# A change to a kernel

A Trainium2 kernel in raw Bass. Each change is traced through the code before it is run; then its result is given, and at the end why.

## The inputs

From the reference program:

~~~python
D_MODEL = 1024
BATCH = 1
SEQ = 256
DEPTH = 1
CTX_LEN = 256
GRID_W = 64
EPS = 1e-6
ML_WIDTH = D_MODEL // 2
ML_HEADS = 4
ML_HEAD_DIM = ML_WIDTH // ML_HEADS
ML_CHUNK = 128
GLA_WIDTH = D_MODEL - ML_WIDTH
GLA_HEADS = 4
GLA_DV = GLA_WIDTH // GLA_HEADS
GLA_KEY_WIDTH = GLA_WIDTH // 2
GLA_DK = GLA_KEY_WIDTH // GLA_HEADS
GLA_RANK = 16
GLA_TAU = 16.0
GLA_CHUNK = 64
CONV_W = 3
MIX_WIDTH = ML_WIDTH + GLA_WIDTH
PROJ_WIDTHS = (ML_WIDTH, ML_WIDTH, ML_WIDTH, ML_WIDTH, 4 * ML_HEADS,
               GLA_KEY_WIDTH, GLA_KEY_WIDTH, GLA_WIDTH, GLA_WIDTH, 2 * GLA_RANK)
P_TOTAL = sum(PROJ_WIDTHS)
PEER_HEADS = 8
PEER_NKEYS = 128
PEER_EXPERTS = PEER_NKEYS * PEER_NKEYS
PEER_TOPK = 16
PEER_QDIM = 256
PEER_BLOCK = 128
DEPTH_2 = 2
HEAD_DIM = 64
ROPE_THETA = 10000.0
ATTN_SCALE = HEAD_DIM ** -0.5
Q_BLOCK = 128
ATT_WIDTH = D_MODEL // 2
ATT_HEADS = ATT_WIDTH // HEAD_DIM
ATT_KV_HEADS = ATT_HEADS // 4
ATT_GROUP = ATT_HEADS // ATT_KV_HEADS
NA_WIDTH = D_MODEL // 4
def setup_inputs(seed=0):
    out = dict(first_inputs(seed))
    for name, value in second_inputs(seed + 1).items():
        if name != "x":
            out[name + "_2"] = value
    return out
def setup_inputs(seed=0):
    import zlib
    import numpy as np
    out = dict(_drawn_inputs(seed))
    spreads = {}
    factors = {'norm1_g': 7.104,
     'ml_norm_g': 28.588,
     'gla_alpha_b': 6.839,
     'gla_norm_g': 8.0,
     'norm2_g': 6.04,
     'norm_f_g': 2.727,
     'ctx_2': 3.488,
     'norm_gain_2': 8.0,
     'b_mod_2': 4.913,
     'att_q_gain_2': 8.0,
     'att_k_gain_2': 8.0,
     'pool_scale_2': 8.0,
     'na_q_gain_2': 8.0,
     'na_k_gain_2': 8.0,
     'na_rpb_2': 26.56}
    for name, (base, spread) in spreads.items():
        noise = np.random.default_rng([zlib.crc32(name.encode()), seed]).standard_normal(out[name].shape)
        drawn = base * np.exp(spread * noise) if base else spread * noise
        out[name] = jnp.asarray(drawn.astype(out[name].dtype))
    for name, factor in factors.items():
        out[name] = (out[name] * factor).astype(out[name].dtype)
    return out
~~~

## The kernel

This version passes the check below. Parts that the changes do not touch are left out, as marked.

~~~python
from contextlib import ExitStack
import numpy as np
import concourse.bass as bass
from concourse import mybir
F32 = mybir.dt.float32
F32R = mybir.dt.float32r
U32 = mybir.dt.uint32
ACT = mybir.ActivationFunctionType
ALU = mybir.AluOpType
AX = mybir.AxisListType.X
P = 128
D = 1024
C = D // P
T = 256
NT = T // P
GRID = 64
EPS = 1e-6
WT = 2048
WC = WT // C
WSLOTS = 4
# ... lines 21 to 26 left out
HEADS = 4
# ... lines 28 to 35 left out
IN_TILES = ([(None, 48)] + [(MQ + i * WC, WC) for i in range(2)] + [(MK + i * WC, WC) for i in range(2)]
            + [(MV + i * WC, WC) for i in range(2)] + [(MO + i * WC, WC) for i in range(2)]
            + [(GQ, WC), (GK, WC)] + [(GV + i * WC, WC) for i in range(2)] + [(GR + i * WC, WC) for i in range(2)])
N_MOD1, N_IN, N_OUT, N_WQ = 6 * D // WC, len(IN_TILES), D // WC, 2048 // WC
# ... lines 40 to 43 left out
N_PRE = N_MOD1 + 2 * N_MOD2 + N_IN + N_OUT + N_WQ + 1
N_PEER = 64
IN2 = 2816
N_IN2 = IN2 // WC
N_TILES = N_PRE + 2 * N_PEER + 2 * (N_IN2 + N_OUT)
AQ, AK, AV, AG, BZ, BG, NQ, NK, NV, NG = 0, 512, 640, 768, 1280, 1536, 1792, 2048, 2304, 2560
# ... lines 50 to 55 left out
def attn_list(layer):
    return [(layer, src, kind, tt, h) for src in ((0, 1) if layer == 0 else (0,))
            for kind, heads in (("a", 8), ("n", 4)) for tt in range(NT) for h in range(heads)]
# ... lines 59 to 64 left out
def qk_pairs(layer, src):
    ps = [("aqT", h, AQ + 64 * h) for h in range(0, 8, 2)] + [("akT", 0, AK)]
    ps += [("nqT", h, NQ + 64 * h) for h in (0, 2)] + [("nkT", h, NK + 64 * h) for h in (0, 2)]
    if layer == 1 and src == 1:
        ps = [q for q in ps if q[0] in ("akT", "nkT")]
    return ps
def norm_groups(layer, src):
    gs = [(AQ, 8, "aq"), (AK, 2, "ak"), (NQ, 4, "nq"), (NK, 4, "nk")]
# ... lines 73 to 82 stand in the diff
    def add(self, name, n):
        self.at[name] = (self.n, n)
        self.n += n
    def __getitem__(self, name):
        o, n = self.at[name]
        return slice(o, o + n)
def layouts():
    a, b, c, v, r1, r2 = (Layout() for _ in range(6))
    for n, w in (("ident", P), ("ones", P), ("zero", P), ("iota", P)):
        a.add(n, w)
    for n, w in (("tri_ml", 2 * 256), ("tri_gla", 2 * P), ("sel", HEADS * P), ("reset", 2 * T), ("half", 2)):
        b.add(n, w)
    for n, w in (("cos", NT * 64), ("sin", NT * 64), ("namask", GRID)):
        c.add(n, w)
    for n, w in (("cond", 4 * C), ("bmod1", 48), ("bmod2", 48), ("norm1", C), ("norm2", C), ("normg2", 2 * C),
                 ("conv", 3 * C), ("alpha_b", 4), ("gate_b", 4)):
        v.add(n, w)
    for n, w in (("ml_g", 512), ("gla_g", 512)):
        r1.add(n, w)
    for layer in range(2):
# ... lines 103 to 106 left out
def constants():
    a, b, c, _, _, _ = layouts()
# ... lines 109 to 125 left out
    for tt in range(NT):
# ... lines 127 to 145 left out
def build(nc, W, CA, CB, CC, POOL, VEC, ROW1, NORMF, ROW2, LRW2, POOLW, X, CTX, CTX2, RPB, OUT):
    la, lb, lc, lv, lr1, lr2 = layouts()
    with ExitStack() as ctx:
# ... lines 149 to 151 left out
        def S(name):
            if name not in sems:
                sems[name] = ctx.enter_context(nc.semaphore(name))
            return sems[name]
# ... lines 156 to 160 left out
        ring = sb("ring", [P, WSLOTS, WT])
# ... lines 162 to 166 left out
        rs = sb("rs", [P, 6, 80])
        tiny = sb("tiny", [P, 6, 16])
        AR = 39000
        arena_at = nc.sbuf_base
        arena = sb("arena", [P, AR])
# ... lines 172 to 176 left out
        cursor = [0]
# ... lines 178 to 221 left out
        cursor[0] = base
# ... lines 223 to 236 left out
        cursor[0] = base
# ... lines 238 to 245 left out
        cursor[0] = 64 * T
# ... lines 247 to 259 left out
        cursor[0] = P * T
        peT = h2T
        def parts(name, at, *shape):
            return nc.alloc_sbuf_tensor_at(name, [P] + list(shape), F32R, offset=at)
        w_rest = parts("w_rest", ring_at, WSLOTS, WT)
        w_high = parts("w_high", arena_at + 4 * cursor[0], 2, HALF)
        dif = bump(2, 4, P)
        cursor[0] += 2 * HALF - 2 * 4 * P
        h2_high = parts("h2_high", arena_at + 4 * cursor[0], C, T)
        g_high = parts("g_high", arena_at + 4 * cursor[0], 2, 2, T)
        g_rest = parts("g_rest", arena_at + 4 * cursor[0] + 4096, 2, 2, T)
        oh = bump(2, 2, 4, P)
        h2_rest = parts("h2_rest", arena_at + 4 * cursor[0], C, T)
        selT = bump(3, T)
        cursor[0] += C * T - 3 * T
        assert cursor[0] <= AR
        cursor[0] = 0
        hT2, mixT3 = region(0, C, 2 * T), region(0, 2, C, T)
        in_rest = parts("in_rest", arena_at, 2 * C * T)
        in_high = parts("in_high", arena_at + 4 * 2 * C * T, 2 * C * T)
        aqT = bump(8, T)
        akT = bump(2, 2 * T)
        nqT = bump(4, T)
        assert cursor[0] == 2 * C * T
# ... lines 284 to 294 stand in the diff
        diag2 = region(cursor[0] - 2048, C, P)
        plT = bump(4, T)
        braw = bump(NT, HEADS, T)
        poolc = bump(NT, 4, T)
        row2 = bump(lr2.n)
        normf = bump(D)
# ... lines 301 to 306 stand in the diff
            u = units[key]
            eng.wait_ge(S("emptied_" + u["by"]), u["idx"] + 1)
        def take(eng, key):
            u = units[key]
            eng.wait_ge(S(u["sem"]), u["val"])
            return banks[u["bank"]]
        freed = {"dve": 0, "act": 0}
        def free(ins, key):
            u = units[key]
            assert freed[u["by"]] == u["idx"], (key, freed, u)
            freed[u["by"]] += 1
            ins.then_inc(S("emptied_" + u["by"]), 1)
        def w3(w):
            return w.rearrange("p (c n) -> p c n", c=C)
        block = ctx.enter_context(nc.Block())
        @block.tensor
        def _(pe):
# ... lines 324 to 342 left out
            def close_unit(ins, weights=False):
                u = units[opened[0]]
                opened[0] = None
                if weights:
                    u["sem"], u["val"] = "tile_used", tiles_n[0]
                    ins.then_inc(S("tile_used"), 1)
# ... lines 349 to 352 left out
            def weights():
# ... lines 354 to 360 left out
            def modulation(n=1):
                for _ in range(n):
# ... lines 363 to 368 left out
                    for k in range(2):
# ... lines 370 to 372 left out
                        if k == 0:
                            last.then_inc(S("tile_used"), 1)
# ... lines 375 to 385 left out
            def transposed(key, src_tiles, by):
                for cc in range(4):
                    bank = open_unit(key + (cc,), by)
                    for k in range(2):
                        for tt in range(NT):
                            last = pe.transpose(bank[:, k * T + tt * P:k * T + tt * P + P],
                                                src_tiles[tt][:, (2 * cc + k) * P:(2 * cc + k + 1) * P], ident)
                    close_unit(last)
# ... lines 394 to 403 left out
            for src in range(2):
                pe.wait_ge(S("xn_ready"), 2 * src + 2)
# ... lines 406 to 555 left out
            pe.wait_ge(S("xn_ready"), 6)
# ... lines 557 to 591 left out
            def experts(first, split, split_before):
                with pe.Fori(0, U_HALF) as it:
                    for k in range(WSLOTS):
# ... lines 595 to 611 left out
                        last.then_inc(S("tile_used"), 1)
# ... lines 613 to 634 left out
            with pe.Fori(0, N_PEER // WSLOTS) as it:
                for k in range(WSLOTS):
# ... lines 637 to 644 left out
                    last.then_inc(S("tile_used"), 1)
            tiles_n[0] = N_PRE + 2 * N_PEER
# ... lines 647 to 655 left out
            n_xn, n_attn, n_gap, parts_n = 6, 0, 0, 0
            hT_parts = [p.rearrange("p (c t) -> p c t", c=C) for p in (in_high[:, :], in_rest[:, :])]
            mT_parts = [[p.rearrange("p (s c t) -> p s c t", s=2, c=C)[:, src] for p in (in_high[:, :], in_rest[:, :])]
                        for src in range(2)]
            def weights_in_parts():
                n = tiles_n[0]
                m = n - N_PRE - 2 * N_PEER
# ... lines 663 to 691 stand in the diff
                        continue
                    for n, (buf, h, col) in enumerate(qk_pairs(layer, src)):
                        qk_transpose(layer, src, n, col)
                for n, (buf, h, col) in enumerate(qk_pairs(layer, 1)):
# ... lines 696 to 698 left out
                for part in range(1 if layer else 2):
                    mine = [a for a in todo if a[1] == part]
                    if part == 1:
                        for n, (buf, h, col) in enumerate(qk_pairs(layer, 1)):
                            if buf in ("aqT", "nqT"):
                                qk_transpose(layer, 1, n, col)
                    stored(pe, [k for k in order if k[0] == "qk" and units[k]["by"] == "act"][-1])
                    stored(pe, [k for k in order if k[0] == "qk" and units[k]["by"] == "dve"][-1])
                    if part == 0:
                        pe.wait_ge(S("bias_ready"), layer + 1)
                    def scores(a):
                        _, src, kind, tt, h = a
                        lo, n = (0, 512) if src == 0 else (T, T)
                        q, k = (aqT[0:64, h, :], akT[0:64, h // 4, :]) if kind == "a" else \
                               (nqT[0:64, h, :], nkT[0:64, h, :])
                        bank = open_unit(("s",) + a, "act")
                        biased = kind == "n" and src == 0
                        last = pe.matmul(bank[:, 0:n], lhsT=q[:, tt * P:(tt + 1) * P], rhs=k[:, lo:lo + n],
                                         start=True, stop=not biased)
                        if biased:
                            last = pe.matmul(bank[:, 0:T], lhsT=ident, rhs=bm[:, tt, h, :], start=False, stop=True)
                        close_unit(last)
                    scores(mine[0])
                    scores(mine[1])
                    for i, a in enumerate(mine):
                        _, src, kind, tt, h = a
                        nst = 4 if src == 0 else 2
                        bank = open_unit(("t",) + a, "dve")
                        stored(pe, ("s",) + a)
# ... lines 728 to 733 left out
                        stored(pe, ("t",) + a)
                        if h == 0 and n_gap >= 2:
                            pe.wait_ge(S("att_free"), n_gap - 1)
                        v0 = AV + (h // 4) * 64 if kind == "a" else NV + h * 64
                        for st in range(nst):
                            zt = st if src == 0 else 2 + st
# ... lines 740 to 746 left out
                    for gp in range(2):
                        bank = open_unit(("pl", layer, src, gp), "dve")
                        for k in range(2):
                            g = 2 * gp + k
                            for st in range(NT):
                                last = mm(bank[0:64, k * T:(k + 1) * T],
                                          z[:, 2 * src + st, BZ + g * 64:BZ + (g + 1) * 64],
# ... lines 754 to 756 left out
                    stored(pe, ("pl", layer, src, 1))
# ... lines 758 to 762 left out
                srcs = (0, 1) if layer == 0 else (0,)
                for src in srcs:
                    pe.wait_ge(S("diag_ready"), 2 + 2 * layer + src)
                    for half in range(2):
                        bank = open_unit(("gb", layer, src, half), "act")
# ... lines 768 to 778 stand in the diff
        def _(sp):
            def fetch(row, k):
                sp.dma_start(ring[:, k, :], W[row]).then_inc(S(f"tile_landed{k}"), 16)
            for k in range(WSLOTS):
                fetch(k, k)
            rounds = (N_TILES - WSLOTS) // WSLOTS
            with sp.Fori(0, rounds) as it:
                for k in range(WSLOTS):
                    row = sp.snap(it * WSLOTS + WSLOTS + k)
                    used = sp.snap(it * WSLOTS + k + 1)
                    sp.wait_ge(S("tile_used"), used)
                    fetch(row, k)
            for n in range(WSLOTS * (rounds + 1), N_TILES):
                sp.wait_ge(S("tile_used"), n - WSLOTS + 1)
# ... lines 793 to 797 left out
        def _(pool):
# ... lines 799 to 828 left out
            pool.dma_start(c2, CTX2.rearrange("b (t p) d -> p (b t) d", p=P)).then_inc(c2n, 16)
            pool.dma_start(poolc.rearrange("p a b c -> p (a b c)"), POOL).then_inc(c2n, 16)
            pool.dma_start(cC, CC).then_inc(c2n, 16)
            pool.dma_start(row2, ROW2.partition_broadcast(P)).then_inc(c2n, 16)
            for layer in range(2):
                pool.dma_start(plw[0:64, layer], POOLW[layer].rearrange("g i o -> i g o")).then_inc(c2n, 16)
# ... lines 835 to 841 stand in the diff
                    for tile in range(N_IN2):
                        weight_rest(tile)
                    pool.wait_ge(S("bias_ready"), 1)
                for qr in range(4):
                    for h in range(HEADS):
                        off = ((layer * HEADS + h) * 15 + 7 - qr) * 31 - 48
                        dst = braw[(qr % 2) * 64:(qr % 2) * 64 + 64, qr // 2, h, :]
                        pool.dma_start(dst.rearrange("p (r c) -> p r c", r=4),
                                       bass.AP(tensor=RPB.tensor, offset=off, ap=[[1, 64], [31, 4], [1, 64]])
                                       ).then_inc(S(f"rpb_loaded{layer}"), 16)
            for tile in range(N_IN2, 2 * (N_IN2 + N_OUT)):
                weight_rest(tile)
        @block.scalar
        def _(act):
            steps = [0]
            def link(ins):
                steps[0] += 1
                ins.then_inc(S("act_step"), 1)
                act.wait_ge(S("act_step"), steps[0])
            n_rsqrt = [0]
            def rsqrt(n):
                n_rsqrt[0] += 1
                act.wait_ge(S("ms_ready"), n_rsqrt[0])
                link(nc.scalar.activation(rs[:, 2, 0:n], rs[:, 1, 0:n], ACT.Ln))
                nc.scalar.activation(rs[:, 3, 0:n], rs[:, 2, 0:n], ACT.Exp, scale=-0.5).then_inc(S("r0_ready"), 1)
            n_ss = [0]
            def square_sums(tiles, junk):
                for i, t in enumerate(tiles):
                    if n_ss[0]:
                        act.wait_ge(S("ss_ready"), n_ss[0])
                    n_ss[0] += 1
                    nc.scalar.activation(junk, t, ACT.Square, accum_out=rs[:, 0, i:i + 1]
                                         ).then_inc(S("ss_ready"), 1)
# ... lines 875 to 883 left out
            nc.scalar.activation(condt[:, :, :].rearrange("p c v -> p (c v)"), vec[:, lv["cond"]], ACT.Exp,
                                 scale=-1.0).then_inc(S("cond_exp"), 1)
            square_sums([x[:, 0, :], x[:, 1, :], cx[:, 0, :], cx[:, 1, :]], sqj)
            rsqrt(4)
            def copy_out(key, dst, src=None, scale=None):
                bank = take(act, key)
                src = bank[:, :] if src is None else src(bank)
                if scale is None:
                    free(nc.scalar.copy(dst, src), key)
                else:
                    free(nc.scalar.mul(dst, src, scale), key)
            pair = lambda b: b[:, :].rearrange("p (a n) -> p a n", a=2)
# ... lines 896 to 932 left out
            nc.scalar.activation(em[0:HEADS], em[0:HEADS], ACT.Exp, scale=-1.0).then_inc(S("em_ready"), 1)
            stored(act, ("gr", 1))
            nc.scalar.activation(ogt, og, ACT.Exp, scale=-1.0).then_inc(S("og_exp"), 1)
# ... lines 936 to 958 left out
            nc.scalar.activation(lt, lt, ACT.Exp).then_inc(S("kdec_exp"), 1)
            nc.scalar.activation(eend, eend, ACT.Exp).then_inc(S("kdec_exp"), 1)
            modulation(MOD_LATER["kdn"])
            act.wait_ge(S("q_log"), 1)
            nc.scalar.activation(lt[:, :, :, T:2 * T], lt[:, :, :, 0:T], ACT.Exp, scale=-1.0).then_inc(S("q_exp"), 1)
            nc.scalar.activation(lt[:, :, :, 0:T], lt[:, :, :, 0:T], ACT.Exp).then_inc(S("q_exp"), 1)
            nc.scalar.activation(lbm[:, :, :, 0:T], lbm[:, :, :, 0:T], ACT.Exp).then_inc(S("q_exp"), 1)
# ... lines 966 to 982 left out
            nc.scalar.activation(h2_high[:, :, :], h2T[:, :, :], ACT.Copy).then_inc(S("h2_high_ready"), 1)
# ... lines 984 to 990 left out
            act.sem_inc(S("u_bank_free"), WSLOTS)
# ... lines 992 to 1001 left out
            def gelu(k, used, col):
                act.wait_ge(S("tile_used"), used)
# ... lines 1004 to 1019 left out
            for tt in range(NT):
                nc.scalar.activation(bests[:, tt], bests[:, tt], ACT.Exp).then_inc(S("smax_exp"), 1)
# ... lines 1022 to 1040 left out
            with act.Fori(0, N_PEER // WSLOTS) as it:
                for k in range(WSLOTS):
                    used = act.snap(it * WSLOTS + N_PRE + N_PEER + k - 1)
                    col = act.snap(it * (2 * WSLOTS) + 2 * k)
                    landed = act.snap(it * 16 + 16 * ((N_PRE + N_PEER) // WSLOTS + 1))
                    idx = [act.snap(it * (2 * WSLOTS) + N_SPLIT2 + 2 * k + a - 1) for a in range(2)]
                    act.wait_ge(S("tile_used"), used)
                    nc.scalar.activation(g_high[:, k % 2], GH[:, bass.ds(col, 2), :], ACT.Copy
# ... lines 1049 to 1051 left out
            square_sums([x[:, 0, :], x[:, 1, :]], z[:, 0, 0:D])
            rsqrt(2)
            n_attn, n_x = 0, 2
            def in_part(src, high):
                nc.scalar.activation(high, src, ACT.Copy).then_inc(S("in_high_ready"), 1)
            def weight_high(m):
# ... lines 1058 to 1093 stand in the diff
                        lo = src * T if buf in ("akT", "nkT") else 0
                        copy_out(("qk", layer, src, n), bufs[buf][0:64, h:h + 2, lo:lo + T],
                                 lambda b: b[0:64, :].rearrange("p (a t) -> p a t", a=2))
                for n, (buf, h, col) in enumerate(qk_pairs(layer, 0)):
                    qk_out(0, n, buf, h)
                for n, (buf, h, col) in enumerate(qk_pairs(layer, 1)):
# ... lines 1100 to 1102 left out
                for part in range(1 if layer else 2):
                    mine = [a for a in todo if a[1] == part]
                    if part == 1:
                        for n, (buf, h, col) in enumerate(qk_pairs(layer, 1)):
                            if buf in ("aqT", "nqT"):
                                qk_out(1, n, buf, h)
                    for i, a in enumerate(mine):
                        _, src, kind, tt, h = a
                        n = 512 if src == 0 else T
                        act.wait_ge(S("negmax_ready"), n_attn + i + 1)
                        if i >= 2:
                            take(act, ("t",) + mine[i - 2])
                        bank = take(act, ("s",) + a)
                        u = n_attn + i
                        g = attn_group(layer, src, kind, tt)
                        if h == 0 and g >= 2:
                            act.wait_ge(S("att_free"), g - 1)
                        free(nc.scalar.activation(pw[:, u % 2, 0:n], bank[:, 0:n], ACT.Exp,
# ... lines 1121 to 1126 stand in the diff
                        copy_out(("gb", layer, src, half), g2b[:, src, half * 512:(half + 1) * 512])
                    for cc in range(4):
                        copy_out(("mT", layer, src, cc), mixT3[:, src, 2 * cc:2 * cc + 2, :], pair)
# ... lines 1130 to 1136 stand in the diff
            steps = [0]
            def link(ins):
                steps[0] += 1
                ins.then_inc(S("dve_step"), 1)
                dve.wait_ge(S("dve_step"), steps[0])
            tt_, ts_, stt = nc.vector.tensor_tensor, nc.vector.tensor_scalar, nc.vector.scalar_tensor_tensor
            n_rsqrt = [0]
            def rsqrt(n, width):
                n_rsqrt[0] += 1
                ms, r, a = rs[:, 1, 0:n], rs[:, 3, 0:n], rs[:, 4, 0:n]
                ts_(ms, rs[:, 0, 0:n], 1.0 / width, EPS, ALU.mult, ALU.add).then_inc(S("ms_ready"), 1)
                dve.wait_ge(S("r0_ready"), n_rsqrt[0])
                link(tt_(a, r, r, ALU.mult))
                link(tt_(a, a, ms, ALU.mult))
                link(ts_(a, a, -0.5, 1.5, ALU.mult, ALU.add))
                link(tt_(r, r, a, ALU.mult))
            n_ss = [0]
            def norm_rows(tiles, outs):
                n_ss[0] += len(tiles)
                dve.wait_ge(S("ss_ready"), n_ss[0])
                rsqrt(len(tiles), D)
                for i, (t, o) in enumerate(zip(tiles, outs)):
                    ts_(o, t, rs[:, 3, i:i + 1], None, ALU.mult).then_inc(S("xn_ready"), 1)
            def bc(ap, shape, axis):
                return ap.unsqueeze(axis).to_broadcast(shape)
# ... lines 1162 to 1189 left out
            for d in range(2):
                for g in range(2):
                    bank = take(dve, ("gate", d, g))
                    o = lv["gate_b"].start + d * 2 + g
                    dst = (gi, gf)[g]
# ... lines 1195 to 1218 left out
            dve.sem_inc(S("conv_done"), 1)
# ... lines 1220 to 1242 left out
            dve.sem_inc(S("gate_rows_ready"), 1)
# ... lines 1244 to 1262 left out
            for h in range(HEADS):
# ... lines 1264 to 1266 left out
                for d in range(2):
# ... lines 1268 to 1272 left out
                    else:
# ... lines 1274 to 1277 left out
                        dve.sem_inc(S("P_ready"), 1)
                for d in range(2):
# ... lines 1280 to 1287 left out
                    for tt in range(NT):
                        dst = hcat[:, tt, h * P:(h + 1) * P]
# ... lines 1290 to 1296 left out
            dve.sem_inc(S("mlstm_done"), 1)
# ... lines 1298 to 1318 left out
            dve.sem_inc(S("kdec_log"), 1)
# ... lines 1320 to 1331 left out
            dve.sem_inc(S("q_log"), 1)
# ... lines 1333 to 1351 left out
            dve.sem_inc(S("gla_q_ready"), 1)
            for step in range(7):
                for d in range(2):
# ... lines 1355 to 1361 left out
                    for j in range(2):
                        for par in range(2):
                            pr, cols = slice(par * 64, par * 64 + 64), slice(par * P, par * P + P)
# ... lines 1365 to 1382 left out
            dve.sem_inc(S("hcat_ready"), 1)
# ... lines 1384 to 1391 left out
            dve.sem_inc(S("diag_ready"), 1)
            for tt in range(NT):
# ... lines 1394 to 1396 left out
                dve.sem_inc(S("sq_used"), 1)
# ... lines 1398 to 1403 left out
            dve.sem_inc(S("mix_ready"), 1)
            stored(dve, ("gbc", 1))
            def residual(key, dst, gate, i, tmp):
                bank = take(dve, key)
                cols = slice(i * WC, (i + 1) * WC)
# ... lines 1409 to 1414 left out
            dve.sem_inc(S("x_ready"), 1)
# ... lines 1416 to 1449 left out
            dve.sem_inc(S("smax_log"), 1)
# ... lines 1451 to 1456 left out
            dve.sem_inc(S("topk_done"), 1)
# ... lines 1458 to 1467 left out
            dve.wait_ge(S("tile_used"), N_PRE + N_PEER)
            link(nc.vector.tensor_copy(selT[:, 0:2, :].rearrange("p a t -> p (a t)"), banks[6][:, :]))
            link(nc.vector.tensor_copy(selT[:, 2, :], banks[7][:, 0:T]))
            dve.sem_inc(S("selT_stored"), 1)
            dve.wait_ge(S("u_bank_free"), WSLOTS + N_PEER)
            dve.sem_inc(S("w_bank_free"), 2)
# ... lines 1474 to 1502 left out
            dve.wait_ge(S("tile_used"), N_PRE + 2 * N_PEER)
# ... lines 1504 to 1506 left out
            dve.sem_inc(S("peT_ready"), 1)
            for tt in range(NT):
                for half in range(2):
                    bank = take(dve, ("pe", tt, half))
                    cols = slice(half * 512, (half + 1) * 512)
                    free(tt_(x[:, tt, cols], x[:, tt, cols], bank[:, :], ALU.add), ("pe", tt, half))
            stored(dve, ("pe", 1, 1))
            dve.sem_inc(S("x_ready"), 1)
            dve.wait_ge(S("ss_ready"), n_ss[0] + 2)
            n_ss[0] += 2
            rsqrt(2, D)
            dve.wait_ge(S("const2_loaded"), 16 * N_CONST2)
            for tt in range(NT):
                link(stt(out=x[:, tt, :], in0=x[:, tt, :], scalar=rs[:, 3, tt:tt + 1], in1=normf, op0=ALU.mult,
                         op1=ALU.mult))
            dve.sem_inc(S("x_ready"), 1)
            in_n = [0]
            def in_rests(whole, high, rest):
                in_n[0] += 1
                dve.wait_ge(S("in_high_ready"), in_n[0])
                tt_(rest, whole, high.bitcast(F32), ALU.subtract).then_inc(S("in_rest_ready"), 1)
            for layer in range(2):
                for g in (0, 1):
# ... lines 1530 to 1572 stand in the diff
                            sn = cC[:, lc["sin"].start + tt * 64:lc["sin"].start + tt * 64 + 64]
                            r0 = rt[:, 0, :].rearrange("p (h n) -> p h n", n=64)
                            link(tt_(r0, q, bc(cs, [P, 10, 64], 1), ALU.mult))
                            for hf in range(2):
                                for a in range(2):
                                    o, s = a * 32 + hf * 16, a * 32 + (1 - hf) * 16
                                    r1 = rt[:, 1, :].rearrange("p (h n) -> p h n", n=64)
                                    link(tt_(r1[:, :, o:o + 16], q[:, :, s:s + 16], bc(sn[:, o:o + 16], [P, 10, 16], 1),
                                             ALU.mult))
                            link(tt_(z[:, tt, 0:640], rt[:, 0, :], rt[:, 1, :], ALU.add))
                    dve.sem_inc(S("qk_ready"), 1)
                dve.wait_ge(S(f"rpb_loaded{layer}"), 16 * 16)
                for tt in range(NT):
                    for h in range(HEADS):
                        link(tt_(bm[:, tt, h, :].rearrange("p (r c) -> p r c", r=4),
# ... lines 1588 to 1602 stand in the diff
                        lo = src * T if buf in ("akT", "nkT") else 0
                        key = ("qk", layer, src, n)
                        bank = take(dve, key)
                        free(nc.vector.tensor_copy(bufs[buf][0:64, h:h + 2, lo:lo + T],
                                                   bank[0:64, :].rearrange("p (a t) -> p a t", a=2)), key)
                for n, (buf, h, col) in enumerate(qk_pairs(layer, 0)):
                    qk_out(0, n, buf, h)
                for n, (buf, h, col) in enumerate(qk_pairs(layer, 1)):
# ... lines 1611 to 1613 left out
                for part in range(1 if layer else 2):
                    mine = [a for a in todo if a[1] == part]
                    if part == 1:
                        for n, (buf, h, col) in enumerate(qk_pairs(layer, 1)):
                            if buf in ("aqT", "nqT"):
                                qk_out(1, n, buf, h)
                    def negmax(a):
                        u = attn_index(a)
                        n = 512 if a[1] == 0 else T
                        bank = take(dve, ("s",) + a)
                        i = u % 16
                        link(nc.vector.tensor_reduce(tiny[:, 0, i:i + 1], bank[:, 0:n], AX, ALU.max))
                        ts_(tiny[:, 1, i:i + 1], tiny[:, 0, i:i + 1], -1.0, None, ALU.mult
                            ).then_inc(S("negmax_ready"), 1)
                    negmax(mine[0])
                    negmax(mine[1])
                    for i, a in enumerate(mine):
                        _, src, kind, tt, h = a
                        nst = 4 if src == 0 else 2
                        bank = take(dve, ("t",) + a)
                        free(nc.vector.tensor_copy(pt[:, attn_index(a) % 2, 0:nst, :],
                                                   bank[:, 0:nst * P].rearrange("p (s t) -> p s t", s=nst)),
                             ("t",) + a)
                        if i + 2 < len(mine):
                            negmax(mine[i + 2])
                        if h == (7 if kind == "a" else 3):
                            g = attn_group(layer, src, kind, tt)
                            dve.wait_ge(S("att_filled"), g + 1)
                            hs = h + 1
                            zt, mo, gc = 2 * src + tt, (0 if kind == "a" else 768), (AG if kind == "a" else NG)
                            link(nc.vector.reciprocal(tiny[:, 4, 0:hs], tiny[:, 2 + g % 2, 0:hs]))
                            m = mix3[:, zt, mo:mo + hs * 64]
                            link(tt_(m.rearrange("p (h n) -> p h n", n=64),
                                     banks[6 + g % 2][:, 0:hs * 64].rearrange("p (h n) -> p h n", n=64),
                                     bc(tiny[:, 4, 0:hs], [P, hs, 64], 2), ALU.mult))
                            dve.sem_inc(S("att_free"), 1)
                            link(tt_(m, m, z[:, zt, gc:gc + hs * 64], ALU.mult))
                    src = part
                    for gp in range(2):
                        key = ("pl", layer, src, gp)
# ... lines 1654 to 1662 left out
                for src in srcs:
# ... lines 1664 to 1666 left out
                    dve.sem_inc(S("diag_ready"), 1)
                    dve.sem_inc(S("mix_ready"), 1)
# ... lines 1669 to 1677 left out
                if layer == 0:
                    dve.sem_inc(S("x_ready"), 1)
                else:
                    dve.sem_inc(S("x_final"), 1)
def weight_stream(i):
    def cols(w, starts):
        out = []
        for a in starts:
            t = w[:, a:a + WC]
            out.append(t.reshape(C, P, WC).transpose(1, 0, 2).reshape(P, WT))
        return out
    w_in = i["w_in"][0]
    small = np.concatenate([w_in[:, MG:MG + 16], w_in[:, GLR:GLR + 32], np.zeros((D, WC - 48), np.float32)], 1)
    mods = cols(i["w_mod"][0], range(0, 6 * D, WC))
    for l in range(2):
        mods += cols(i["w_mod_2"][l], range(0, 3 * D, WC))
    tiles = mods[:2 * MOD_FIRST] + cols(small, [0]) + cols(w_in, [a for a, _ in IN_TILES[1:]])
    tiles += mods[2 * MOD_FIRST:] + cols(i["w_out"][0], range(0, D, WC))
    tiles += cols(i["peer_wq"][0], range(0, 2048, WC))
    tiles.append(i["peer_keys"][0].transpose(3, 0, 1, 2).reshape(P, WT))
    u = i["peer_u"][0].reshape(P, N_PEER, 2, C, P).transpose(1, 4, 2, 3, 0).reshape(N_PEER, P, WT)
# ... lines 1699 to 1705 stand in the diff
    col = lambda a: np.asarray(a).reshape(-1, P).T
    v = np.zeros((P, lv.n), np.float32)
    cs = [i["c"], i["c_ctx"], i["c_2"], i["c_ctx_2"]]
    v[:, lv["cond"]] = np.stack([col(c) for c in cs], 2).reshape(P, 4 * C)
# ... lines 1710 to 1721 left out
def kernel(**inputs):
# ... lines 1723 to 1726 left out
    vec, row1, row2 = small_inputs(i)
    arrays = dict(W=weight_stream(i), CA=a, CB=b, CC=c, POOL=pool, VEC=vec, ROW1=row1,
                  NORMF=i["norm_f_g"][None], ROW2=row2, LRW2=i["gla_lr_w2"][0], POOLW=i["pool_w_2"],
                  X=i["x"], CTX=i["ctx"], CTX2=i["ctx_2"], RPB=i["na_rpb_2"][..., ::-1])
# ... lines 1731 to 1737 left out
~~~

## The check

Each version is built for the chip and then run in the instruction-level simulator with its race detector on. The run must end, and the outputs must be finite and agree with the reference within bounds. A version can fail by a data race, a semaphore race, a deadlock, NaN or inf, wrong values, a read of memory that it has not written, or a refusal by the build. The simulator fills memory that was never written with NaN and refuses most reads of bytes that still belong to an earlier tile.

## Change 1, to the kernel above

~~~diff
--- before.py
+++ after.py
@@ -73,10 +73,18 @@
     if layer == 1 and src == 1:
         gs = [g for g in gs if g[2] in ("ak", "nk")]
     return gs
+def norm_spans(layer, src):
+    gs = norm_groups(layer, src)
+    if len(gs) == 2:
+        return [(c, h, [(0, h, n)]) for c, h, n in gs]
+    return [(a[0], a[1] + b[1], [(0, a[1], a[2]), (a[1], b[1], b[2])]) for a, b in (gs[0:2], gs[2:4])]
 def n_norms(layer, src):
     return NT * sum(g[1] for g in norm_groups(layer, src))
+Z_ORDER = tuple(c // WC for c in (AQ, AQ + WC, AK, NQ, NK, NV, BZ, AG, AG + WC, BG, NG))
+Z_GATES = tuple(c // WC for c in (AG, AG + WC, BG, NG))
+Z_QK = 5
 def z_tiles(layer, src):
-    return (2, 8, 9) if layer == 1 and src == 1 else tuple(range(N_IN2))
+    return tuple(i for i in Z_ORDER if layer == 0 or src == 0 or i in (AK // WC, NK // WC, NV // WC))
 class Layout:
     def __init__(self):
         self.at, self.n = {}, 0
@@ -284,11 +292,13 @@
         nkT = bump(4, 2 * T)
         bm = bump(NT, HEADS, T)
         c2 = bump(NT, D)
+        wq_high = parts("wq_high", arena_at + 4 * cursor[0], 4, IN2)
         z = bump(4, IN2)
-        w2_high = parts("w2_high", arena_at + 4 * cursor[0], 2, WT)
+        wb_high = parts("wb_high", arena_at + 4 * cursor[0], WT)
         xn3 = bump(4, D)
         mix3 = xn3
         rt = bump(2, 640)
+        wa_high = parts("wa_high", arena_at + 4 * cursor[0], WT)
         ytmp2 = shaped(rt[:, 0, 0:512], (NT, WC))
         pw = bump(2, 512)
         pt = bump(2, 4, P)
@@ -301,6 +311,12 @@
         plw = bump(2, 4, 64)
         cC = bump(lc.n)
         g2b = bump(2, D)
+        def high_of(m):
+            i = m % (N_IN2 + N_OUT)
+            if i < N_IN2:
+                return (wb_high if i % 2 else wa_high)[:, :].rearrange("p (a n) -> p a n", a=4)
+            return (wb_high[:, :].rearrange("p (a n) -> p a n", a=4) if (i - N_IN2) % 2
+                    else wq_high[:, :, 0:2 * WC])
         units, order, emptied_n = {}, [], {"dve": 0, "act": 0}
         tiles_n, before_peer = [0], {}
         def stored(eng, key):
@@ -663,29 +679,35 @@
                 tiles_n[0] += 1
                 pe.wait_ge(S("w2_high_ready"), m + 1)
                 pe.wait_ge(S("w2_rest_ready"), m + 1)
-                return w3(w2_high[:, m % 2, :]), w3(w_rest[:, n % WSLOTS, :])
+                return high_of(m), w3(w_rest[:, n % WSLOTS, :])
             def rows_in_parts(key, h, cols, w, by, weights):
                 bank = open_unit(key, by)
                 for tt in range(NT):
                     at = slice(cols + tt * P, cols + tt * P + P)
                     for i, (hp, wp) in enumerate(((h[0], w[0]), (h[1], w[0]), (h[0], w[1]))):
                         for c in range(C):
-                            last = pe.matmul(bank[:, tt * WC:(tt + 1) * WC], lhsT=hp[:, c, at], rhs=wp[:, c, :],
+                            wc = wp[:, c, :] if i == 2 else wp[:, c // 2, c % 2 * WC:(c % 2 + 1) * WC]
+                            last = pe.matmul(bank[:, tt * WC:(tt + 1) * WC], lhsT=hp[:, c, at], rhs=wc,
                                              start=(i == 0 and c == 0), stop=(i == 2 and c == C - 1))
                 close_unit(last, weights)
             for layer in range(2):
-                for src in range(2):
-                    n_xn += 2
-                    pe.wait_ge(S("xn_ready"), n_xn)
-                    transposed(("hT2", layer, src), [xn3[:, 2 * src + tt, :] for tt in range(NT)], "dve")
-                parts_n += 8
-                pe.wait_ge(S("in_rest_ready"), parts_n)
-                for i in range(N_IN2):
+                n_xn += 2
+                pe.wait_ge(S("xn_ready"), n_xn)
+                transposed(("hT2", layer, 0), [xn3[:, tt, :] for tt in range(NT)], "dve")
+                pe.wait_ge(S("in_rest_ready"), parts_n + 4)
+                for pos, i in enumerate(Z_ORDER):
                     w = weights_in_parts()
                     two = i in z_tiles(layer, 1)
                     rows_in_parts(("z", layer, i, 0), hT_parts, 0, w, "act", weights=not two)
+                    if pos == 0:
+                        n_xn += 2
+                        pe.wait_ge(S("xn_ready"), n_xn)
+                        transposed(("hT2", layer, 1), [xn3[:, 2 + tt, :] for tt in range(NT)], "dve")
+                        parts_n += 8
+                        pe.wait_ge(S("in_rest_ready"), parts_n)
                     if two:
-                        rows_in_parts(("z", layer, i, 1), hT_parts, T, w, "dve", weights=True)
+                        rows_in_parts(("z", layer, i, 1), hT_parts, T, w, "act", weights=True)
+                stored(pe, ("z", layer, Z_ORDER[-1], 0 if layer else 1))
                 for src in range(2):
                     pe.wait_ge(S("qk_ready"), 2 * layer + src + 1)
                     if src == 1:
@@ -768,11 +790,12 @@
                         close_unit(mm(bank[:, :], ones, diag2[:, 4 * half:4 * half + 4, :]))
                     pe.wait_ge(S("mix_ready"), 2 + 2 * layer + src)
                     transposed(("mT", layer, src), [mix3[:, 2 * src + tt, :] for tt in range(NT)], "act")
-                parts_n += 4 * len(srcs)
-                pe.wait_ge(S("in_rest_ready"), parts_n)
                 for i in range(N_OUT):
                     w = weights_in_parts()
                     for src in srcs:
+                        if i == 0:
+                            parts_n += 4
+                            pe.wait_ge(S("in_rest_ready"), parts_n)
                         rows_in_parts(("y2", layer, i, src), mT_parts[src], 0, w, "dve", weights=(src == srcs[-1]))
             assert tiles_n[0] == N_TILES
         @block.sync
@@ -835,7 +858,8 @@
             def weight_rest(m):
                 k = (N_PRE + 2 * N_PEER + m) % WSLOTS
                 pool.wait_ge(S("w2_high_ready"), m + 1)
-                nc.gpsimd.tensor_tensor(w_rest[:, k, :], ring[:, k, :], w2_high[:, m % 2, :].bitcast(F32),
+                four = lambda t: t.rearrange("p (a n) -> p a n", a=4)
+                nc.gpsimd.tensor_tensor(four(w_rest[:, k, :]), four(ring[:, k, :]), high_of(m).bitcast(F32),
                                         ALU.subtract).then_inc(S("w2_rest_ready"), 1)
             for layer in range(2):
                 if layer == 1:
@@ -1058,36 +1082,40 @@
                 n = N_PRE + 2 * N_PEER + m
                 act.wait_ge(S(f"tile_landed{n % WSLOTS}"), 16 * (n // WSLOTS + 1))
                 act.wait_ge(S("tile_used"), n - 1)
-                nc.scalar.activation(w2_high[:, m % 2, :], ring[:, n % WSLOTS, :], ACT.Copy
+                nc.scalar.activation(high_of(m), ring[:, n % WSLOTS, :].rearrange("p (a n) -> p a n", a=4), ACT.Copy
                                      ).then_inc(S("w2_high_ready"), 1)
             act.wait_ge(S("const2_loaded"), 16 * N_CONST2)
             for layer in range(2):
                 n_x += 1
                 act.wait_ge(S("x_ready"), n_x)
-                square_sums([x[:, 0, :], x[:, 1, :], c2[:, 0, :], c2[:, 1, :]], z[:, 0, 0:D])
-                rsqrt(4)
-                for src in range(2):
+                square_sums([x[:, 0, :], x[:, 1, :]], z[:, 0, 0:D])
+                rsqrt(2)
+                square_sums([c2[:, 0, :], c2[:, 1, :]], z[:, 0, 0:D])
+                first = layer * (N_IN2 + N_OUT)
+                def h_parts(src):
                     for cc in range(4):
                         stored(act, ("hT2", layer, src, cc))
                         in_part(hT2[:, 2 * cc:2 * cc + 2, src * T:(src + 1) * T],
                                 in_high[:, :].rearrange("p (c t) -> p c t", c=C)[:, 2 * cc:2 * cc + 2,
                                                                                  src * T:(src + 1) * T])
-                first = layer * (N_IN2 + N_OUT)
                 weight_high(first)
-                for i in range(N_IN2):
-                    if i + 1 < N_IN2:
-                        weight_high(first + i + 1)
-                    copy_out(("z", layer, i, 0), z[:, 0:2, i * WC:(i + 1) * WC], pair)
-                act.wait_ge(S("tile_used"), N_PRE + 2 * N_PEER + first + N_IN2)
-                for src in ((0, 1) if layer == 0 else (0,)):
-                    stored(act, ("z", layer, N_IN2 - 1, src))
-                    for tt in range(NT):
-                        zt = 2 * src + tt
-                        for o, (col, n) in zip((0, 512, 768), ((AG, 512), (BG, 256), (NG, 256))):
-                            last = nc.scalar.activation(xn3[:, zt, o:o + n], z[:, zt, col:col + n], ACT.Exp, scale=-1.0)
-                    last.then_inc(S("gate2_exp"), 1)
-                for src in range(2):
-                    rsqrt(n_norms(layer, src))
+                h_parts(0)
+                weight_high(first + 1)
+                rsqrt(2)
+                for pos, i in enumerate(Z_ORDER):
+                    if 1 <= pos < N_IN2 - 1:
+                        weight_high(first + pos + 1)
+                    for src in range(2):
+                        if i in z_tiles(layer, src):
+                            dst, key = z[:, 2 * src:2 * src + 2, i * WC:(i + 1) * WC], ("z", layer, i, src)
+                            if i in Z_GATES:
+                                free(nc.scalar.activation(dst, pair(take(act, key)), ACT.Silu), key)
+                            else:
+                                copy_out(key, dst, pair)
+                        if pos == 0 and src == 0:
+                            h_parts(1)
+                    if pos == Z_QK:
+                        rsqrt(n_norms(layer, 0) + n_norms(layer, 1))
                 bufs = dict(aqT=aqT, akT=akT, nqT=nqT, nkT=nkT)
                 def qk_out(src, n, buf, h):
                     if n % 2:
@@ -1121,6 +1149,7 @@
                                                   bias=tiny[:, 1, u % 16:u % 16 + 1],
                                                   accum_out=tiny[:, 2 + g % 2, h:h + 1]), ("s",) + a)
                     n_attn += len(mine)
+                weight_high(first + N_IN2)
                 srcs = (0, 1) if layer == 0 else (0,)
                 for src in srcs:
                     for half in range(2):
@@ -1130,7 +1159,7 @@
                         stored(act, ("mT", layer, src, cc))
                         in_part(mixT3[:, src, 2 * cc:2 * cc + 2, :],
                                 in_high[:, :].rearrange("p (s c t) -> p s c t", s=2, c=C)[:, src, 2 * cc:2 * cc + 2])
-                for i in range(N_OUT):
+                for i in range(1, N_OUT):
                     weight_high(first + N_IN2 + i)
         @block.vector
         def _(dve):
@@ -1530,43 +1559,40 @@
                     o = lv["normg2"].start + C * layer
                     link(stt(out=gain[:, 3 + g, :], in0=mod2[:, layer, 8:16, g], scalar=1.0, in1=vec[:, o:o + C],
                              op0=ALU.add, op1=ALU.mult))
-                norm_rows([x[:, 0, :], x[:, 1, :], c2[:, 0, :], c2[:, 1, :]], [xn3[:, i, :] for i in range(4)])
-                for src in range(2):
+                for src, rows in ((0, x), (1, c2)):
+                    norm_rows([rows[:, tt, :] for tt in range(NT)], [xn3[:, 2 * src + tt, :] for tt in range(NT)])
                     modulated(("hT2", layer, src), lambda c: hT2[:, c, src * T:(src + 1) * T], 3 + src,
                               lambda c: mod2[:, layer, c, src:src + 1])
                     for cc in range(4):
                         at = (slice(None), slice(2 * cc, 2 * cc + 2), slice(src * T, (src + 1) * T))
                         in_rests(hT2[at], *[p[:, :].rearrange("p (c t) -> p c t", c=C)[at] for p in (in_high, in_rest)])
-                for i in z_tiles(layer, 1):
-                    bank = take(dve, ("z", layer, i, 1))
-                    free(nc.vector.tensor_copy(z[:, 2:4, i * WC:(i + 1) * WC],
-                                               bank[:, :].rearrange("p (t n) -> p t n", t=NT)), ("z", layer, i, 1))
-                stored(dve, ("z", layer, z_tiles(layer, 1)[-1], 1))
-                stored(dve, ("z", layer, N_IN2 - 1, 0))
                 if layer == 0:
                     for l2 in range(2):
                         for nm in ("aq", "nq"):
                             g = row2[:, lr2[f"{nm}{l2}"]]
                             link(ts_(g, g, 64.0 ** -0.5, None, ALU.mult))
+                stored(dve, ("z", layer, Z_ORDER[Z_QK - 1], 1))
+                n = 0
                 for src in range(2):
-                    groups = norm_groups(layer, src)
-                    n = 0
-                    for tt in range(NT):
-                        for col, heads, name in groups:
-                            zz = z[:, 2 * src + tt, col:col + heads * 64]
-                            link(tt_(rt[:, 0, 0:heads * 64], zz, zz, ALU.mult))
-                            link(nc.vector.tensor_reduce(rs[:, 0, n:n + heads],
-                                                         rt[:, 0, 0:heads * 64].rearrange("p (h n) -> p h n", n=64),
-                                                         AX, ALU.add))
-                            n += heads
-                    rsqrt(n, 64)
-                    n = 0
-                    for tt in range(NT):
-                        for col, heads, name in groups:
+                    for col, heads, _ in norm_spans(layer, src):
+                        zz = z[:, 2 * src:2 * src + 2, col:col + heads * 64]
+                        sq = rt[:, :, 0:heads * 64]
+                        link(tt_(sq, zz, zz, ALU.mult))
+                        link(nc.vector.tensor_reduce(rs[:, 0, n:n + 2 * heads].rearrange("p (t h) -> p t h", t=2),
+                                                     sq.rearrange("p t (h n) -> p t h n", n=64), AX, ALU.add))
+                        n += 2 * heads
+                rsqrt(n, 64)
+                n = 0
+                for src in range(2):
+                    for col, heads, names in norm_spans(layer, src):
+                        for tt in range(NT):
                             zz = z[:, 2 * src + tt, col:col + heads * 64].rearrange("p (h n) -> p h n", n=64)
                             link(tt_(zz, zz, bc(rs[:, 3, n:n + heads], [P, heads, 64], 2), ALU.mult))
-                            link(tt_(zz, zz, bc(row2[:, lr2[f"{name}{layer}"]], [P, heads, 64], 1), ALU.mult))
                             n += heads
+                            for h, hs, name in names:
+                                zh = zz[:, h:h + hs]
+                                link(tt_(zh, zh, bc(row2[:, lr2[f"{name}{layer}"]], [P, hs, 64], 1), ALU.mult))
+                    for tt in range(NT):
                         if src == 0:
                             q = z[:, tt, 0:640].rearrange("p (h n) -> p h n", n=64)
                             cs = cC[:, lc["cos"].start + tt * 64:lc["cos"].start + tt * 64 + 64]
@@ -1588,15 +1614,8 @@
                                  braw[:, tt, h, :].rearrange("p (r c) -> p r c", r=4)[:, :, ::-1],
                                  bc(cC[:, lc["namask"]], [P, 4, GRID], 1), ALU.add))
                 dve.sem_inc(S("bias_ready"), 1)
+                stored(dve, ("z", layer, Z_ORDER[-1], 0 if layer else 1))
                 srcs = (0, 1) if layer == 0 else (0,)
-                for src in srcs:
-                    dve.wait_ge(S("gate2_exp"), 2 * layer + src + 1)
-                    for tt in range(NT):
-                        zt = 2 * src + tt
-                        link(ts_(xn3[:, zt, :], xn3[:, zt, :], 1.0, None, ALU.add))
-                        link(nc.vector.reciprocal(xn3[:, zt, :], xn3[:, zt, :]))
-                        for o, (col, n) in zip((0, 512, 768), ((AG, 512), (BG, 256), (NG, 256))):
-                            link(tt_(z[:, zt, col:col + n], z[:, zt, col:col + n], xn3[:, zt, o:o + n], ALU.mult))
                 bufs = dict(aqT=aqT, akT=akT, nqT=nqT, nkT=nkT)
                 def qk_out(src, n, buf, h):
                     if n % 2 == 0:
@@ -1699,7 +1718,7 @@
     v = i["peer_v"][0].reshape(P, N_PEER, 2, D).transpose(1, 0, 2, 3).reshape(N_PEER, P, WT)
     rest = []
     for l in range(2):
-        rest += cols(i["w_in_2"][l], range(0, IN2, WC)) + cols(i["w_out_2"][l], range(0, D, WC))
+        rest += cols(i["w_in_2"][l], [WC * t for t in Z_ORDER]) + cols(i["w_out_2"][l], range(0, D, WC))
     return np.concatenate([np.stack(tiles), u, v, np.stack(rest)])
 def small_inputs(i):
     _, _, _, lv, _, _ = layouts()
~~~

### Trace

1. The diff, in order.
- Adds `norm_spans`, `Z_ORDER`, `Z_GATES`, `Z_QK`, and gives `z_tiles` a new order.
- Replaces `w2_high` by `wq_high` (on `z`), `wb_high` (on `xn3`) and `wa_high` (after `rt`), chosen by `high_of(m)`.
- PE: weights are indexed as [4, 512]; src 0 is transposed and tile 0 multiplied before src 1; all z units go to act.
- PE output projection: waits `in_rest_ready` per source.
- Pool: `weight_rest` uses the new views.
- ACT: sums and rsqrt are split by source, gates use `Silu`, one `rsqrt` runs at position 5, and the first output weight moves up.
- DVE: norms are split by source, z copies dropped, head norms joined, gate arithmetic dropped, and the z-end wait moved below the `bm` loop.
- Host: tiles follow `Z_ORDER`.

2. Tile order. `Z_ORDER` is 0, 1, 2, 7, 8, 9, 5, 3, 4, 6, 10 and visits all eleven tiles. The host emits those columns and PE consumes them in the same order. Layer 1, src 1 keeps 2, 8, 9, the old set. This closes.

3. High buffers. `i = m % 15`. Positions 0, 2, ..., 10 take wa and 1, ..., 9 take wb; 11 and 13 take wq; 12 and 14 take wb; 15 takes wa. Is any buffer reused after one tile? Never below distance two, and `act.wait_ge(S("tile_used"), n - 1)` means tile n-2 is consumed. This closes.

4. `wa_high` bytes. It starts after `rt` and is 2048 words. `pw` is 1024 and `pt` is 2*4*128 = 1024, so it covers exactly those, plus `diag2` at `cursor[0] - 2048`. Can attention write `pw` while tile 10 is read? ACT copies out the last z unit first, and DVE executes `stored(dve, ("z", layer, Z_ORDER[-1], ...))` before `pt`. `diag2` is last read before `x_ready`, which ACT awaits before m=15. This closes.

5. `wb_high` is `xn3[:, 0:2]`. Its first write, `weight_high(first + 1)`, follows `h_parts(0)`, which awaits the stored `hT2` of src 0, hence PE's transposes. Norm rows of src 1 go to rows 2 and 3, which are disjoint. `mix3` writes follow the z-end wait on DVE. This closes.

6. `wq_high[:, :, 0:512]` is the AQ columns of all four z rows. The write for m=11 comes after ACT's attention loop. Q transposes have been drained by then. The view is 4 by 512 = 2048 elements, matching the c//2, c%2 indexing. This closes.

7. Split rsqrt. ACT's second `square_sums` writes `rs[:, 0]` after waiting for `ms_ready`, whose DVE instruction read it. DVE's second rsqrt comes after `in_rests` of src 0, which needs `h_parts(0)`. ACT places its second `rsqrt(2)` after that. Neither waits on the other in a cycle. The junk in `z[:, 0, 0:D]` precedes z copies with a round trip through DVE between. This closes.

8. Unit order. PE opens act units as (z,0,0), (z,0,1), (z,1,0), ...; ACT frees them in that order. DVE frees eight `hT2` units and then qk. The `freed` assertion holds.

9. Joined norms. Layer 0: 2*18 per source, 72 in total, within `rs` width 80; layer 1: 36+12 = 48. AQ+AK is columns 0 to 639, and NQ+NK is 1792 to 2303; both are contiguous. The reduction writes [t, h] and the multiply walks tt then heads, so indices match. The wait on position 4, src 1 covers all tiles used.

10. Moved wait. Before, `stored(dve, ("z", layer, N_IN2 - 1, 0))` stood above the norms and so above the `bm` writes. Now only position 4 is awaited there. What does `bm` share? After `cursor[0] = 0`, `aqT`, `akT`, `nqT` take 2048+1024+1024 = 4096 words, as the assertion states. `nkT` takes 4*512 = 2048, at words 4096 to 6143. `bm` takes 2*4*256 = 2048, at 6144 to 8191. `in_high` is at `arena_at + 4 * 2 * C * T`, word 4096, with 4096 words. So `bm` is the upper half of `in_high`: chunks c = 4 to 7 for both sources.

11. Who reads that half late? `rows_in_parts(("z", layer, i, 0), hT_parts, ...)` uses `lhsT=hp[:, c, at]` with `h[0]` = `in_high`, c = 0 to 7, for every position 0 to 10. PE therefore still needs it at position 10.

12. Could another wait order DVE behind that? DVE's `rsqrt(n, 64)` waits `r0_ready`, which ACT gives at `if pos == Z_QK`, after the position 5 copy-outs. Positions 0 to 5 are covered. Positions 6 to 10 are not. The RoPE steps are DVE links on `dve_step`. `rpb_loaded0` comes from DMAs that Pool issues before its tile loop in layer 0, so it says nothing about PE. In layer 1 Pool has done the 11 rests of layer 0 and awaited `bias_ready` 1, again nothing about layer 1's z matmuls. The Z-end wait comes after `dve.sem_inc(S("bias_ready"), 1)`, below the writes.

13. Middle trip: position 8 in layer 0. PE waits for ACT's high part and Pool's rest, then streams `in_high` chunks 4 to 7. DVE, released at position 5, may write `bm[:, tt, h, :]` to the same bytes. PE and DVE are independent engines ordered only by semaphores, as the Trainium skill's architecture page says. Nothing orders these two.

14. The remaining places. Writes to `aqT` and its peers come from qk units, which PE opens after `stored(pe, ("z", layer, Z_ORDER[-1], ...))`, so those aliases are ordered. `Silu` reads PSUM and writes SBUF, which is legal. `in_rest_ready` counts 4, 8, then 4 per source, matching the in-part calls that are printed; DVE's mixT calls are left out.

15. Weighing. The buffer moves and counts close. The unordered pair is DVE's `bm` write against PE's `in_high` reads at positions 6 to 10, in both layers. It exists on every schedule as a missing edge; damaged values would be a consequence only if timing allows it, and the detector should report the pair first. The forecast is a data race.

Verdict before the run: it fails with a data race (chance of passing: 4 in 100).

### Result

The version failed with a data race.

~~~text
RaceCondition: Single-core race (core 0)
WRITE(arena) without proper synchronization with prior op READ(in_high_56) which is PE instruction #8573, but this WRITE is only synchronized with PE instructions through #8360.
Prior Instruction I-3342 :  PE Matmult out=[dt.float32@bank3_set:[[512, 128], [1, 256]]] in=[dt.float32r@w_rest_49_set+1024:[[8192, 128], [1, 256]], dt.float32r@in_high_56_set+2048:[[4096, 128], [1, 128]]] start_tensor_calc=False stop_tensor_calc=False tile_size=(128, 128) tile_position=(0, 0) 
Current Instruction I-9295 : DVE TensorTensor wait:S[rpb_loaded0]>=256 out=[dt.float32@arena_set+6144:[[39000, 128], [1, 256]]] in=[dt.float32@arena_set+30015:[[39000, 128], [64, 4], [-1, 64]], dt.float32@arena_set+36864:[[39000, 128], [0, 4], [1, 64]]] op=AluOpType.add  update:S[dve_step]++1
~~~

## Trying a fix

Steps 10 to 13 found this. `arena+6144` is `bm`, the upper half of `in_high`; PE #8573 reads it, while DVE is ordered only through #8360 and has waited `rpb_loaded0>=256`. The z-end wait must precede the `bm` writes, after `qk_ready`.

~~~diff
--- before.py
+++ after.py
@@ -1608,4 +1608,5 @@
                             link(tt_(z[:, tt, 0:640], rt[:, 0, :], rt[:, 1, :], ALU.add))
                     dve.sem_inc(S("qk_ready"), 1)
+                stored(dve, ("z", layer, Z_ORDER[-1], 0 if layer else 1))
                 dve.wait_ge(S(f"rpb_loaded{layer}"), 16 * 16)
                 for tt in range(NT):
@@ -1615,5 +1616,4 @@
                                  bc(cC[:, lc["namask"]], [P, 4, GRID], 1), ALU.add))
                 dve.sem_inc(S("bias_ready"), 1)
-                stored(dve, ("z", layer, Z_ORDER[-1], 0 if layer else 1))
                 srcs = (0, 1) if layer == 0 else (0,)
                 bufs = dict(aqT=aqT, akT=akT, nqT=nqT, nkT=nkT)
~~~

ACT frees the last z unit only after PE's last z matmul, so the moved wait covers every `in_high` read in both layers. No cycle arises: ACT's remaining z copies need nothing later from DVE, and Pool makes layer 0's eleven rests before awaiting `bias_ready`. Counts and space are unchanged. The risk left is a second fault in the output projection or layer 1 that the first run never reached; a pass is likelier. Chance of passing: 86 in 100.

The patched version passed the check.

The patch cures the fault: it restores the missing edge, and the run with both layers passed the check; the patched version was not run on a chip. It gives up the overlap of the `bm` writes with tile positions 6 to 10. The wait cannot go back above the norms, where the passing kernel had it. ACT now calls `rsqrt(n_norms(layer, 0) + n_norms(layer, 1))` at position 5 and waits there for `ms_ready`, which DVE gives in the norms. DVE would wait for the last z unit, which ACT frees only after that `rsqrt`, and both would stand still. "every `in_high` read" holds for z matmuls only: the output projection reads it later through `mT_parts`.

## Why change 1 failed

The rule comes from the message: a write to bytes that another engine reads needs a wait that covers the last such read, whatever name the bytes carry. The passing kernel had it above the norms, in `stored(dve, ("z", layer, N_IN2 - 1, 0))` for source 0 and `stored(dve, ("z", layer, z_tiles(layer, 1)[-1], 1))` for source 1. The skill's architecture page calls unsynchronized access to one memory by independent engines a real hazard, so a chip could get wrong z values (not run).

The trace in hindsight. The forecast was right. Steps 10 to 12 decided it: they place `bm` on the upper half of `in_high` and show that no wait reaches past position 5. The position in step 13, position 8, is the place of the reported read. A position takes 2 * 48 = 96 matmuls, and the read is number 213 after #8360: 192 for positions 6 and 7, then the 21st of position 8, which is `i == 2`, `c == 4` of source 0. The offsets 1024 in `w_rest` and 2048 in `in_high` agree. The failing run stopped in layer 0, so it did not show the same pair in layer 1 (step 15), and step 14 left out DVE's mixT calls. The patched version's pass supports the closings on buffers and counts in steps 2 to 9, in the simulator only.

To carry over. When a wait for the last matmul of a stage is narrowed or moved down, list every write between its old and new place and compare their addresses in words with the operands those matmuls still read, alternative names for the same memory included.
